# A change to a kernel

A Trainium2 kernel in raw Bass. Each change is traced through the code before it is run; then its result is given, and at the end why.

## The inputs

From the reference program:

~~~python
D_MODEL = 1024
BATCH = 1
SEQ = 256
DEPTH = 2
N_A_LAYERS = DEPTH // 2
N_B_LAYERS = DEPTH - N_A_LAYERS
CONV_WIDTH = 31
DIFF_HEADS = 8
DIFF_HEAD_DIM = 64
DIFF_V_DIM = 2 * DIFF_HEAD_DIM
ROT_DIM = DIFF_HEAD_DIM // 4
ROPE_THETA = 500000.0
Q_BLOCK = 128
MEM_TOKENS = 256
MEM_HEADS = 4
MEM_HEAD_DIM = D_MODEL // MEM_HEADS
FFN_HIDDEN = -(-(8 * D_MODEL) // (3 * 256)) * 256
RMS_EPS = 1e-6
LN_EPS = 1e-5
SUBLN_EPS = 1e-5
DEPTH_2 = 1
HEAD_DIM = 64
N_HEADS = D_MODEL // HEAD_DIM
NSA_HEADS = N_HEADS // 2
SWA_HEADS = N_HEADS - NSA_HEADS
NSA_KV = 2
NSA_GROUP = NSA_HEADS // NSA_KV
SWA_KV = 2
SWA_GROUP = SWA_HEADS // SWA_KV
MIX_WIDTH = (NSA_HEADS + SWA_HEADS) * HEAD_DIM
SWA_WINDOW = 128
NSA_WINDOW = 512
CMP_LEN = 32
CMP_STRIDE = 16
CMP_HIDDEN = 256
SLC_BLOCK = 64
SLC_TOPK = 16
NSA_BRANCHES = 3
BAND_QBLOCK = 128
SLC_QCHUNK = 64
D_FF = 2816
CONV_WIDTH_2 = 3
ROPE_THETA_2 = 10000.0
NEG = -1e30
BIG = 1e9
IN_WIDTH = int(sum(IN_SIZES))
def setup_inputs(seed=0):
    out = dict(first_inputs(seed))
    for name, value in second_inputs(seed + 1).items():
        if name != "x":
            out[name + "_2"] = value
    return out
def setup_inputs(seed=0):
    import zlib
    import numpy as np
    out = dict(_drawn_inputs(seed))
    spreads = {}
    factors = {'norm_mix': 3.047,
     'norm_mem': 8.0,
     'conv_b_pw1': 4.466,
     'conv_ln_b': 3.877,
     'kv_norm': 3.374,
     'diff_lambda_q1': 3.781,
     'diff_lambda_k1': 5.542,
     'diff_lambda_q2': 2.847,
     'diff_lambda_k2': 5.1,
     'diff_subln_g': 3.686,
     'swa_sinks_2': 4.062,
     'conv_b_2': 3.345}
    for name, (base, spread) in spreads.items():
        noise = np.random.default_rng([zlib.crc32(name.encode()), seed]).standard_normal(out[name].shape)
        drawn = base * np.exp(spread * noise) if base else spread * noise
        out[name] = __import__('jax').numpy.asarray(drawn.astype(out[name].dtype))
    for name, factor in factors.items():
        out[name] = (out[name] * factor).astype(out[name].dtype)
    return out
~~~

## The kernel

This version passes the check below. Parts that the changes do not touch are left out, as marked.

~~~python
import concourse.bass as bass
from concourse import mybir
from contextlib import ExitStack, contextmanager
import math
import numpy as np
F32 = mybir.dt.float32
F32R = mybir.dt.float32r
BF16 = mybir.dt.bfloat16
I32 = mybir.dt.int32
U32 = mybir.dt.uint32
ALU = mybir.AluOpType
ACT = mybir.ActivationFunctionType
AX_X = mybir.AxisListType.X
P = 128
D = 1024
S = 256
NT = S // P
DC = D // P
# ... lines 19 to 37 left out
RMS_EPS, LN_EPS, SUBLN_EPS = 1e-6, 1e-5, 1e-5
# ... lines 39 to 48 left out
T0, G0 = {}, {}
# ... lines 50 to 71 left out
        self.eng, self.sem, self.base, self.k, self.i, self.per = eng, sem, 0, 0, None, 0
    def link(self, ins):
        self.wait(self.mark(ins))
        return ins
    def mark(self, ins):
        ins.then_inc(self.sem, 1)
        self.k += 1
        return self.k
    def wait(self, k):
        at = self.base + k
        self.eng.wait_ge(self.sem, at if self.i is None else self.i * self.per + at)
    @contextmanager
    def loop(self, n, per, start=0):
        self.base += self.k
        self.k = 0
        if n - start == 1:
            yield start
            assert self.k == per, (self.k, per)
            self.base += per
        else:
            with self.eng.Fori(start, n) as i:
                self.i, self.per = i, per
                self.base -= start * per
                yield i
                assert self.k == per, (self.k, per)
                self.i = None
            self.base += n * per
        self.k = 0
@contextmanager
def loop(eng, n, start=0):
    if n - start == 1:
        yield start
    else:
        with eng.Fori(start, n) as i:
            yield i
class Steps:
    def __init__(self, sem, steps):
        self.sem, self.first, self.n = sem, {}, dict(steps)
        total = 0
        for name, n in steps:
            self.first[name] = total
            total += n
    def at(self, name, k=None):
        return self.first[name] + (self.n[name] if k is None else k)
def build(nc, weights, consts, x_in, mem_in, positions, out):
    ctx = ExitStack()
    with ctx:
        def sb(name, shape, dt=F32, where=ctx):
            return where.enter_context(nc.sbuf_tensor(name, shape, dt))
        def sem(name):
            return ctx.enter_context(nc.semaphore(name))
# ... lines 123 to 125 left out
        X = sb("X", [P, DC, S])
        SQ = sb("SQ", [P, DC, S])
# ... lines 128 to 131 left out
        cst = sb("cst", [P, NCONST])
        R = sb("R", [P, S])
        TG, TU = sb("TG", [P, 2, S + 2]), sb("TU", [P, 2, S + 2])
        SG = sb("SG", [P, 2, S])
# ... lines 136 to 145 stand in the diff
        gates = sb("gates", [P, NT, 24])
        HCm = sb("HCm", [P, 2, 2, 32])
        KCm, VCm = sb("KCm", [P, 16]), sb("VCm", [16, P])
        ident_b, causal_b, band_b = (sb(n, [P, P], BF16) for n in ("ident_b", "causal_b", "band_b"))
# ... lines 150 to 152 left out
        A = sb("A", [P, FC, S])
        Af = A[:, :, :].rearrange("p c s -> p (c s)")
        U = Af[:, 0:DC * (S + CONV - 1)].rearrange("p (c s) -> p c s", c=DC)
        UC = A[:, 10:18, :]
        FHf = FH[:, :, :].rearrange("p c s -> p (c s)")
        Ohi, Olo = FH[:, 0:8, :], FH[:, 8:16, :]
        V2 = Af[:, 16 * S:20 * S].rearrange("p (t n) -> p t n", t=NT)
# ... lines 160 to 164 left out
        acc = [ctx.enter_context(nc.psum_tensor(f"acc{j}", [P, 2, S], F32)) for j in range(2)]
        sc = ctx.enter_context(nc.psum_tensor("sc", [P, 4, 2 * S], F32))
        tp = ctx.enter_context(nc.psum_tensor("tp", [P, 2 * S], F32))
        st = ctx.enter_context(nc.psum_tensor("st", [P, 2 * S], F32))
        raw_loaded = [sem(f"raw_loaded{j}") for j in range(2)]
        cst_loaded, x_loaded, mem_loaded, pos_loaded = (sem(n) for n in ("cst_loaded", "x_loaded", "mem_loaded", "pos_loaded"))
# ... lines 171 to 177 stand in the diff
        consts_ready, conv_done, hid_ready, cmp_mm, cmp_ready = (sem(n) for n in ("consts_ready", "conv_done", "hid_ready", "cmp_mm", "cmp_ready"))
# ... lines 179 to 191 stand in the diff
                        ("z", 2), ("outn", 4), ("post", 4), ("up2", 11)])
# ... lines 193 to 198 stand in the diff
        ROTS = {"diffk": 4, "diffq": 4, "win": 7}
        ROT_SLOT = {"diffk": 8, "diffq": 0, "win": 0}
        KC_SLOT, Q_SLOT, KS_SLOT, KW_SLOT, KSW_SLOT, VC_SLOT = 0, 2, 10, 11, 12, 14
        def C(name, a=0, n=None):
            c0, width = C0[name]
            return cst[:, c0 + a:c0 + a + (width - a if n is None else n)]
        def mem_units(layer):
            units = []
            for h in range(MEM_HEADS):
                kv = 2 * DC + 8 * layer + 2 * h
# ... lines 209 to 327 left out
        def _(pe):
# ... lines 329 to 363 left out
            def stage(name, xhi, xlo, turned=False, source=None, norm_name=None, rotated=None):
                start = 0
                if source is not None:
# ... lines 367 to 369 left out
                    if h.n[source] == 4:
# ... lines 371 to 374 left out
                        for m in range(2):
                            mm = columns(0, xhi, xlo, m, range(6, KC), first=False, last=m == 1)
                    else:
                        pe.wait_ge(s_h, h.at(source))
                        for m in range(2):
                            mm = columns(0, xhi, xlo, m)
                    mm.then_inc(tile_done, 1)
                    if norm_name:
                        pe.wait_ge(s_sq, sq.at(SQ_OF[norm_name]))
                        norm_stats(norm_name)
# ... lines 385 to 392 stand in the diff
                for begin, end in ((start, NTILES[name] // 2),) if rotated is None else ((0, 1), (1, 2)):
                  with loop(pe, end, begin) as i:
                    for j in range(2):
                        tile_in(2 * i + (T0[name] + j))
                        pe.wait_ge(acc_free, 2 * i + (G0[name] + j + 1))
                        for m in range(2):
                            mm = columns(j, xhi, xlo, m, turned=turned)
# ... lines 400 to 404 left out
            def down(name, source):
                def group(i, g, follow=False):
                    pe.wait_ge(acc_free, 2 * i + (G0[name] + g + 1))
                    for part in range(3):
# ... lines 409 to 411 left out
                        for some in (ks[:4], ks[4:]):
                            if follow:
                                pe.wait_ge(s_h, h.at(source, some[-1] // 2 + 1))
                            for m in range(2):
                                for k in some:
                                    o = slice(m * P, (m + 1) * P)
                                    mm = three(acc[g][:, m, :], whi[j][:, k - 8 * part, o], wlo[j][:, k - 8 * part, o],
                                               FH[:, k, :], FL[:, k, :], m == k == 0, m == 1 and k == FC - 1)
                        mm.then_inc(tile_done, 1)
                group(0, 0, follow=True)
# ... lines 422 to 445 stand in the diff
                    if s in steps:
                        steps[s]()
                    if s < len(units):
# ... lines 449 to 451 left out
                        for m, (products, masks) in enumerate(u["S"]):
                            dst = sc[:, 2 * (n % 2) + m, :]
                            for k, (q, key) in enumerate(products):
                                mm = pe.matmul(dst[:, 0:u["keys"]], q, key, start=k == 0,
                                               stop=k == len(products) - 1 and not masks)
                            for k, (mask, c0, w) in enumerate(masks):
                                mm = pe.matmul(dst[:, c0:c0 + w], ident_b[:, :], mask if w < P else mask[:, :],
                                               start=False, stop=k == len(masks) - 1)
                        mm.then_inc(s_done, 1)
                    if 2 <= s < len(units) + 2:
# ... lines 462 to 465 left out
                        for m, c0, w, to in u["T"]:
                            mm = pe.transpose(tp[0:w, to:to + P], E[:, n % 3, m, c0:c0 + w], ident)
                        mm.then_inc(t_done, 1)
                    if s >= 3:
# ... lines 470 to 473 left out
                        for (rows, c0, w), v, (kn, p0, pw), first, last in u["PV"]:
                            dst = acc[g % 2][:, :, :].rearrange("p a b -> p (a b)")
                            mm = pe.matmul(dst[rows, c0:c0 + w], v, PT[0:kn, n % 2, p0:p0 + pw], start=first, stop=last)
# ... lines 477 to 481 left out
            wait_h("mem")
            stage("memk", H2hi, H2lo)
            def value_tile(k):
                tile_in(T0["memv"] + k)
                pe.wait_ge(acc_free, G0["memv"] + k + 1)
# ... lines 487 to 509 stand in the diff
                stage(f"memq{layer}", Hhi, Hlo, source=before, norm_name=f"mem{layer}")
                pe.wait_ge(acc_free, G0[f"attn_mem{layer}"] + 2)
                attention(f"attn_mem{layer}")
                stage(f"memo{layer}", Ohi, Olo, source=f"attn_mem{layer}")
                stage(f"gu{layer}", Hhi, Hlo, source=f"memo{layer}", norm_name=f"ffn{layer}")
                down(f"down{layer}", f"gu{layer}")
                if layer == 1:
# ... lines 517 to 522 stand in the diff
                attention("attn_diff")
                pe.wait_ge(s_sq, sq.at("attn_diff"))
                stats("sub", [(2 * hd + tt, [SQ[:, hd, :]], tt) for hd in range(DIFF_HEADS) for tt in range(NT)])
# ... lines 526 to 534 stand in the diff
                pe.wait_ge(acc_free, G0["cmp"] + kv + 1)
                for part in range(2):
                    tile_in(T0["cmp"] + 2 * kv + part)
                    for m in range(2):
                        for k in range(KC):
                            o = slice(m * P, (m + 1) * P)
                            z = [FHf[:, (2 * kv + l) * 480 + (8 * part + k) * 30:][:, 0:30] for l in range(2)]
                            mm = three(acc[kv][:, m, 0:30], whi[part][:, k, o], wlo[part][:, k, o], z[0], z[1],
                                       part == m == k == 0, part == m == 1 and k == KC - 1)
# ... lines 544 to 550 stand in the diff
                                  HCm[:, 0, m, hd * NCMP:(hd + 1) * NCMP], start=m == 0, stop=m == 1)
                for hd in range(2):
                    for m in range(2):
                        mm = pe.matmul(st[0:NCMP, P + 64 * hd:P + 64 * hd + 64], HCm[:, 1, m, hd * NCMP:(hd + 1) * NCMP],
                                       C("cmp_w2", 128 + 64 * m, 64), start=m == 0, stop=m == 1)
                mm.then_inc(cmp_mm, 1)
            pe.wait_ge(rot_used, ROT0["win"] + ROTS["win"])
            attention("attn_nsa", {4: compressed, 10: lambda: pe.wait_ge(cmp_ready, 1)})
            pe.wait_ge(s_sq, sq.at("attn_nsa"))
# ... lines 560 to 571 stand in the diff
            def split(load, j, done=None):
                act.wait_ge(raw_loaded[j], load)
# ... lines 574 to 577 left out
            def ahead(name, i, per, k, last=False):
                if not last:
                    t = T0[name] + k
                    split(16 * (per // 2) * i + 16 * (t // 2 + 2), k % 2, per * i + (t + 1))
# ... lines 582 to 589 left out
            def pair(t, c):
                return t[:, bass.ds(c, 2), :] if not isinstance(c, int) else t[:, c:c + 2, :]
# ... lines 592 to 689 left out
            def conv_products(i, base, b):
# ... lines 691 to 696 left out
                for k in range(CONV_ACT[b]):
# ... lines 698 to 701 left out
                    else:
                        src = U[:, bass.ds(c, 1), tap:tap + S].rearrange("p o s -> p (o s)")
# ... lines 704 to 719 left out
            with loop(act, 4) as i:
                for j in range(2):
                    ahead("memk", i, 2, j)
                    act.activation(pair(MKV, 4 * i + 2 * j), acc[j][:, :, :], ACT.Copy).then_inc(acc_free, 1)
                    conv_products(i, 3, j)
            def value_tile(k):
                ahead("memv", 0, 8, k)
                act.activation(pair(MKV, 2 * DC + 2 * k), acc[k % 2][:, :, :], ACT.Copy).then_inc(acc_free, 1)
            for k in (0, 1):
# ... lines 729 to 746 stand in the diff
                attention(f"attn_mem{layer}")
                residual(f"memo{layer}", 2, [(Hhi, f"g_ffn{layer}")])
                ffn(f"gu{layer}", ACT.Silu)
                if layer == 1:
# ... lines 751 to 756 left out
                for p in range(4):
                    act.wait_ge(s_given, given.at("sub", p + 1))
                    act.activation(Ohi[:, 2 * p:2 * p + 2, :], A[:, 2 * p:2 * p + 2, :], ACT.Copy,
                                   scale=gsub[:, 0:1]).then_inc(s_taken, 1)
# ... lines 761 to 788 left out
        def _(dve):
            ch = Chain(dve, dve_chain)
            link = ch.link
# ... lines 792 to 796 left out
            def ahead(name, i, per, k, last=False):
                if not last:
                    lower(k % 2, 2 * per * i + 2 * (T0[name] + k + 3))
            def tile(name, i, per, k):
                dve.wait_ge(tile_done, per * i + (T0[name] + k + 1))
            def col(name, c):
                return cst[:, bass.ds(c + C0[name][0], 1)] if not isinstance(c, int) else C(name, c, 1)
            def pair(t, c):
                return t[:, bass.ds(c, 2), :] if not isinstance(c, int) else t[:, c:c + 2, :]
            def both(ap):
                return ap.unsqueeze(1).broadcast_to((P, 2, S))
            def out_acc(ins):
                ins.then_inc(acc_free, 1)
            def lo_scaled(dst, src, hi, name, c):
                for k in range(2):
# ... lines 812 to 838 stand in the diff
                        for g in range(2):
                            def weights(ks):
# ... lines 841 to 867 left out
            def first_turn(eng_loop, norm_name):
                return ((0, 1), (1, eng_loop)) if norm_name and eng_loop > 1 else ((0, eng_loop),)
            def evacuate(name, i, j, ins, norm_name, more=None):
# ... lines 871 to 877 stand in the diff
                else:
                    out_acc(ins())
# ... lines 880 to 884 left out
            def rotate(before, name, i, j):
# ... lines 886 to 893 left out
                link(dve.tensor_tensor(out=turned, in0=sc[:, r % 2, :].rearrange("p (a b) -> p a b", a=2), in1=both(sin), op=ALU.mult))
                link(dve.tensor_tensor(out=q, in0=q, in1=both(cos), op=ALU.mult))
                dve.tensor_tensor(out=q, in0=q, in1=turned, op=ALU.add).then_inc(rot_used, 1)
# ... lines 897 to 903 stand in the diff
                                rotate(name, name, i, j)
                            elif before and j == 0:
                                rotate(before, name, i, j)
            def hidden_rest(name, i, src):
                dve.wait_ge(s_taken, 2 * i + taken.at(name, 2))
                dve.tensor_tensor(out=pair(FL, 2 * i), in0=src, in1=f(pair(FH, 2 * i)), op=ALU.subtract).then_inc(s_h, 1)
            def ffn(name, norm_name):
# ... lines 911 to 924 left out
            def short_conv(dst, src, c):
                before = [None, None]
                for tap in range(3):
                    for k in range(2):
# ... lines 929 to 932 left out
                        else:
                            ch.wait(before[k])
                            ins = dve.scalar_tensor_tensor(out=dst[:, k, :], in0=s_, scalar=w, in1=dst[:, k, :],
                                                           op0=ALU.mult, op1=ALU.add)
                        if tap < 2 or k == 0:
                            before[k] = ch.mark(ins)
                return ins
# ... lines 940 to 946 stand in the diff
                        def up_conv():
                            dve.wait_ge(acc_free, 2 * i + (G0[name] + 4))
                            ch.link(short_conv(up, TU, 4 * i + 2))
                        evacuate(name, i, 0, times_r(TG[:, :, 2:2 + S], 0), norm_name, gate_conv)
                        if start:
                            dve.wait_ge(s_given, 2 * i + given.at(name, 0))
# ... lines 953 to 956 left out
                        for k in range(2):
                            ins = dve.scalar_tensor_tensor(out=up[:, k, :], in0=up[:, k, :], scalar=col("cb2", 4 * i + (2 + k)),
# ... lines 959 to 962 left out
            def attention(name, steps={}):
                units, u0 = ATTN[name], U0[name]
                for s in range(len(units) + 6):
# ... lines 966 to 974 left out
                            link(dve.scalar_tensor_tensor(out=mx[:, r, :], in0=mx[:, r, :], scalar=u["scale"], in1=sinks,
                                                          op0=ALU.mult, op1=ALU.max))
# ... lines 977 to 979 left out
                            dve.tensor_scalar(nb[:, r, :], mx[:, r, :], -u["scale"], None, op0=ALU.mult).then_inc(nb_ready, 1)
                    if 1 <= s <= len(units):
# ... lines 982 to 1002 left out
                        if kind == "diff":
                            link(ins)
                            ins = dve.scalar_tensor_tensor(out=e[0], in0=e[1], scalar=rr[:, 1:2], in1=e[0],
# ... lines 1006 to 1031 left out
            dve.tensor_copy(ident_b[:, :], C("ident"))
# ... lines 1033 to 1066 left out
            def conv_chunk(i, base, between):
# ... lines 1068 to 1071 left out
                dst, before = [at(UC), dve_sum], [None, None]
                for tap in range(CONV - sum(CONV_ACT)):
# ... lines 1074 to 1082 left out
                    else:
                        ch.wait(before[k])
                        ins = dve.scalar_tensor_tensor(out=dst[k], in0=taps(tap), scalar=w, in1=dst[k], op0=ALU.mult, op1=ALU.add)
                    before[k] = ch.mark(ins)
                ch.wait(before[0])
                ch.link(dve.tensor_tensor(out=dst[0], in0=dst[0], in1=dst[1], op=ALU.add))
                dve.wait_ge(conv_share, i + (base + 2))
# ... lines 1090 to 1098 stand in the diff
                        dve.wait_ge(acc_free, 2 * i + (G0["pw1"] + 4))
                        dve.wait_ge(s_taken, i + taken.at("pw1", 1))
                        for k in range(2):
                            dve.scalar_tensor_tensor(out=U[:, bass.ds(2 * i + k, 1), CONV - 1:CONV - 1 + S].rearrange("p o s -> p (o s)"),
                                                     in0=TG[:, k, 2:2 + S], scalar=col("b_pw1", 4 * i + k), in1=SG[:, k, :],
                                                     op0=ALU.add, op1=ALU.mult).then_inc(u_ready, 1)
# ... lines 1105 to 1108 left out
                    else:
                        second_tile()
                        gated()
# ... lines 1112 to 1146 stand in the diff
                                rotate(before, name, i, j)
# ... lines 1148 to 1170 stand in the diff
                    dve.tensor_tensor(out=q, in0=sc[:, p, :].rearrange("p (a b) -> p a b", a=2), in1=q, op=ALU.mult).then_inc(s_given, 1)
                for p in range(4):
                    dve.wait_ge(s_taken, taken.at("sub", p + 1))
# ... lines 1174 to 1180 stand in the diff
                for p in range(4):
                    dve.wait_ge(s_taken, taken.at(name, p + 1))
                    lo_scaled(pair(dst, 2 * p), pair(src, 2 * p), pair(hi, 2 * p), gain, 2 * p).then_inc(s_h, 1)
            norm("final")
            for c in range(DC):
                ins = dve.scalar_tensor_tensor(out=X[:, c, :], in0=X[:, c, :], scalar=C("g_final", c, 1), in1=R[:, :],
                                               op0=ALU.mult, op1=ALU.mult)
# ... lines 1188 to 1194 stand in the diff
                if kv:
                    dve.wait_ge(s_h, h.at("z", kv))
                    dve.wait_ge(acc_free, G0["win"] + 8 + 2)
                z = ZT.rearrange("p (j h c) -> p j h c", j=16, h=2)
                for hd in range(2):
                    for half in range(2):
                        rows = slice(64 * half, 64 * half + 64)
                        for jh in range(2):
                            at = (slot0 + hd) * S + half + 16 * jh
                            src = Af[rows, at:at + 16 * NCMP].rearrange("p (c j two) -> p j c two", j=8, two=2)[:, :, :, 0]
# ... lines 1205 to 1213 stand in the diff
                dve.wait_ge(s_given, given.at("z", kv + 1))
                dve.wait_ge(s_taken, taken.at("z", kv + 1))
                dve.tensor_tensor(out=FHf[:, (2 * kv + 1) * 480:(2 * kv + 2) * 480], in0=ZT,
                                  in1=f(FHf[:, 2 * kv * 480:(2 * kv + 1) * 480]), op=ALU.subtract).then_inc(s_h, 1)
# ... lines 1218 to 1222 left out
            def compressed():
                dve.wait_ge(cmp_mm, 1)
                dve.tensor_copy(KCm[:, 0:NCMP], st[:, 0:NCMP])
# ... lines 1226 to 1233 stand in the diff
                o = pair(A, Q_SLOT + 2 * p)
# ... lines 1235 to 1241 stand in the diff
                for c in range(DC):
                    link(dve.scalar_tensor_tensor(out=M2[:, c, :], in0=M2[:, c, :], scalar=C(gain, c, 1), in1=R[:, :],
                                                  op0=ALU.mult, op1=ALU.mult))
                    if c % 2:
                        dve.tensor_tensor(out=pair(X, c - 1), in0=pair(X, c - 1), in1=pair(M2, c - 1), op=ALU.add).then_inc(done, 1)
            add_normed("g_post2", s_given)
# ... lines 1248 to 1254 stand in the diff
            add_normed("g_fpost2", x_final)
def column_tile(w, cols, k0=0):
    part = w[k0:k0 + KC * P][:, cols]
# ... lines 1258 to 1276 left out
        for layer in range(2):
            plain(w[name][layer])
    plain(w["conv_w_pw2"][0])
    for layer in range(2):
# ... lines 1281 to 1291 left out
    win = w["w_in_2"][0]
    at = np.cumsum([0, 512, 128, 128, 128, 128, 128, 128, 24, 512, 128, 128])
    q_n, k_c, v_c, k_s, v_s, k_w, v_w, g_n, q_w, k_sw, v_sw = (int(a) for a in at[:-1])
    pairs = [hd for c in range(4) for hd in (c, 4 + c)]
    both = lambda c: column_tile(win, rng(c, 64) * 2 + rng(c + 64, 64) * 2)
# ... lines 1297 to 1306 left out
    for kv in range(2):
# ... lines 1308 to 1358 left out
    for tt in range(NT):
# ... lines 1360 to 1384 left out
~~~

## The check

Each version is built for the chip and then run in the instruction-level simulator with its race detector on. The run must end, and the outputs must be finite and agree with the reference within bounds. A version can fail by a data race, a semaphore race, a deadlock, NaN or inf, wrong values, a read of memory that it has not written, or a refusal by the build. The simulator fills memory that was never written with NaN and refuses most reads of bytes that still belong to an earlier tile. The race detector takes semaphore waits and drains, with what follows from them, as order. Queue order serves between TensorE's matmuls and transposes, except in the row-tile case below; on another engine it does not order a compute instruction's write after an earlier compute instruction's read, whatever the distance. It also counts as data races, when nothing orders them, two engines on one PSUM bank and 32-partition quadrant, reads included; two matmuls from different row tiles of one tiling mode into one bank and quadrant; and two Pool instructions in which different Q7 cores both read or both write the same 16 partitions, the cores being counted from each operand's start partition. A wait on an engine's compute instruction covers its earlier compute instructions. Most reads of SBUF or PSUM bytes last written under another tensor's name are refused, padding included.

## Change 1, to the kernel above

~~~diff
--- before.py
+++ after.py
@@ -136,10 +136,10 @@
         E = sb("E", [P, 3, 2, S])
         PT = sb("PT", [P, 2, 2 * S])
         rope_c, rope_s = sb("rope_c", [P, S]), sb("rope_s", [P, S])
-        ones = sb("ones", [P, 1])
-        rt = sb("rt", [P, 15, 16])
-        nw = sb("nw", [P, 4, 16])
-        nwi = sb("nwi", [P, 16], I32)
+        ones = sb("ones", [P, P])
+        rt = sb("rt", [P, 4, 16])
+        nw = sb("nw", [P, 3, S])
+        nwi = sb("nwi", [P, S], I32)
         mx, nb, sm, rs = (sb(n, [P, 2, 2]) for n in ("mx", "nb", "smx", "rs"))
         sk, ske = sb("skm", [P, 2, 2]), sb("ske", [P, 2, 2])
         lam, gsub = sb("lamt", [P, 4]), sb("gsub", [P, 1])
@@ -171,7 +171,8 @@
         hi_out, lo_dve, lo_pool = sem("hi_out"), sem("lo_dve"), sem("lo_pool")
         tile_done, acc_free = sem("tile_done"), sem("acc_free")
         s_given, s_taken, s_sq, s_h = sem("given"), sem("taken"), sem("sq_ready"), sem("h_ready")
-        stat_ready, rt_ready, spread_ready, spread_used = (sem(n) for n in ("stat_ready", "rt_ready", "spread_ready", "spread_used"))
+        stat_ready, rt_ready, spread_ready, st_used = (sem(n) for n in ("stat_ready", "rt_ready", "spread_ready", "st_used"))
+        tokens_ready = sem("tokens_ready")
         s_done, nb_ready, exp_done, p_ready = sem("s_done"), sem("nb_ready"), sem("exp_done"), sem("p_ready")
         t_done, pt_ready, pv_done = sem("t_done"), sem("pt_ready"), sem("pv_done")
         rot_ready, rot_used = sem("rot_ready"), sem("rot_used")
@@ -179,13 +180,13 @@
         x_final, out_done, u_ready = sem("x_final"), sem("out_done"), sem("u_ready")
         prod_ready, prod_used, conv_share = sem("prod_ready"), sem("prod_used"), sem("conv_share")
         dve_chain, act_chain, pool_chain = sem("dve_chain"), sem("act_chain"), sem("pool_chain")
-        given = Steps(s_given, [("lam", 1), ("rope", 1), ("ln_sq", 1), ("ln", 4), ("gu0", 11), ("sub", 4), ("gu1", 11),
+        given = Steps(s_given, [("lam", 1), ("rope", 1), ("ln_sq", 4), ("ln", 4), ("gu0", 11), ("sub", 4), ("gu1", 11),
                                 ("final", 4), ("z", 2), ("outn", 4), ("post", 4), ("up2", 22)])
         taken = Steps(s_taken, [("x0", 1), ("mem", 1), ("lam", 1), ("rope", 1), ("pw1", 4), ("ln", 4), ("pw2", 4),
                                 ("attn_mem0", 4), ("memo0", 4), ("gu0", 22), ("down0", 4), ("sub", 4), ("diffo", 4),
                                 ("attn_mem1", 4), ("memo1", 4), ("gu1", 22), ("final", 4), ("z", 2), ("gates", 1),
                                 ("outn", 4), ("post", 4), ("up2", 22)])
-        sq = Steps(s_sq, [("mix0", 1), ("ln", 1), ("pw2", 4), ("memo0", 4), ("down0", 4), ("attn_diff", 8), ("diffo", 4),
+        sq = Steps(s_sq, [("mix0", 1), ("ln", 4), ("pw2", 4), ("memo0", 4), ("down0", 4), ("attn_diff", 8), ("diffo", 4),
                           ("memo1", 4), ("down1", 4), ("final", 4), ("attn_nsa", 8), ("wout", 4), ("post", 4), ("down2", 4)])
         h = Steps(s_h, [("x0", 1), ("mem", 1), ("ln", 4), ("pw2", 4), ("attn_mem0", 4), ("memo0", 4), ("gu0", 11),
                         ("down0", 4), ("sub", 4), ("diffo", 4), ("attn_mem1", 4), ("memo1", 4), ("gu1", 11), ("final", 4),
@@ -193,6 +194,7 @@
         NORMS = ["mix0", "ln_mu", "ln_var", "mem0", "ffn0", "attn1", "sub", "mem1", "ffn1", "final", "pre2", "out2",
                  "post2", "fpre2", "fpost2"]
         N0 = {name: k for k, name in enumerate(NORMS)}
+        RT = {"sub": 0, "out2": 1, "attn1": 2, "pre2": 3}
         SQ_OF = {"mix0": "mix0", "mem0": "pw2", "ffn0": "memo0", "attn1": "down0", "mem1": "diffo", "ffn1": "memo1",
                  "pre2": "final", "fpre2": "post"}
         ROT0 = {"diffk": 0, "diffq": 4, "win": 8}
@@ -385,8 +387,6 @@
                     tile_in(T0[name] + 1)
                     pe.wait_ge(acc_free, G0[name] + 2)
                     columns(1, xhi, xlo, 0)
-                    if norm_name:
-                        spread(norm_name)
                     columns(1, xhi, xlo, 1).then_inc(tile_done, 1)
                     if name in ROT0:
                         turn_back(name, name, 0, 1)
@@ -422,24 +422,34 @@
                 group(0, 1)
                 for g in range(2):
                     group(1, g)
+            def norm_stats(name, src=SQ, ready=None):
+                if N0[name] > 0:
+                    pe.wait_ge(st_used, N0[name])
+                for k in range(DC):
+                    if ready:
+                        ready(k)
+                    mm = pe.matmul(st[:, 0:S], ones[:, :], src[:, k, :], start=k == 0, stop=k == DC - 1)
+                mm.then_inc(stat_ready, 1)
+            def norm(name, before):
+                norm_stats(name, SQ, lambda k: pe.wait_ge(s_sq, sq.at(before, k // 2 + 1)) if k % 2 == 0 else None)
+            def to_tokens(name):
+                pe.wait_ge(st_used, N0[name] + 1)
+                pe.wait_ge(acc_free, G0[{"attn1": "diffk", "pre2": "win"}[name]] + 3)
+                for tt in range(NT):
+                    mm = pe.matmul(st[:, tt:tt + 1], R[0:1, tt * P:(tt + 1) * P], ones[0:1, 0:1], start=True, stop=True)
+                mm.then_inc(tokens_ready, 1)
             def stats(name, jobs):
-                if N0[name] > 0:
-                    pe.wait_ge(spread_used, N0[name])
+                pe.wait_ge(st_used, N0[name])
                 for col, chunks, tt in jobs:
                     for n, ap in enumerate(chunks):
                         mm = pe.matmul(st[:, col:col + 1], ap[:, tt * P:(tt + 1) * P], ones[:, 0:1],
                                        start=n == 0, stop=n == len(chunks) - 1)
                 mm.then_inc(stat_ready, 1)
-            def spread(name, jobs=None):
-                pe.wait_ge(rt_ready, N0[name] + 1)
-                for col, dst in jobs or [(tt, st[:, tt * P:(tt + 1) * P]) for tt in range(NT)]:
-                    mm = pe.matmul(dst, rt[:, N0[name], col:col + 1].broadcast_to((P, P)), ident, start=True, stop=True)
+            def spread(name, jobs):
+                pe.wait_ge(rt_ready, RT[name] + 1)
+                for col, dst in jobs:
+                    mm = pe.matmul(dst, rt[:, RT[name], col:col + 1].broadcast_to((P, P)), ident, start=True, stop=True)
                 mm.then_inc(spread_ready, 1)
-            def norm_stats(name, src=SQ):
-                stats(name, [(tt, [src[:, k, :] for k in range(DC)], tt) for tt in range(NT)])
-            def norm(name, src=SQ):
-                norm_stats(name, src)
-                spread(name)
             def attention(name, steps={}):
                 units, u0 = ATTN[name], U0[name]
                 for s in range(len(units) + 3):
@@ -487,23 +497,12 @@
                 for m in range(2):
                     mm = columns(k % 2, H2hi, H2lo, m, turned=True)
                 mm.then_inc(tile_done, 1)
-            value_tile(0)
-            value_tile(1)
-            pe.wait_ge(spread_used, N0["ln_mu"])
-            for k in range(DC):
-                pe.wait_ge(conv_done, 1 + k + 1)
-                for tt in range(NT):
-                    mm = pe.matmul(st[:, tt:tt + 1], UC[:, k, tt * P:(tt + 1) * P], ones[:, 0:1],
-                                   start=k == tt == 0, stop=k == DC - 1 and tt == NT - 1)
-            mm.then_inc(stat_ready, 1)
-            value_tile(2)
-            spread("ln_mu")
+            for k in (0, 1, 2):
+                value_tile(k)
+            norm_stats("ln_mu", UC, lambda k: pe.wait_ge(conv_done, 1 + k + 1))
             value_tile(3)
-            pe.wait_ge(s_sq, sq.at("ln"))
-            norm_stats("ln_var")
-            value_tile(4)
-            spread("ln_var")
-            for k in (5, 6, 7):
+            norm("ln_var", "ln")
+            for k in (4, 5, 6, 7):
                 value_tile(k)
             stage("pw2", Ohi, Olo, source="ln")
             for layer, before in ((0, "pw2"), (1, "diffo")):
@@ -517,6 +516,7 @@
                     break
                 stage("diffk", Hhi, Hlo, source="down0", norm_name="attn1")
                 stage("diffq", H2hi, H2lo, rotated="diffk")
+                to_tokens("attn1")
                 stage("diffv", Hhi, Hlo, turned=True, rotated="diffq")
                 pe.wait_ge(acc_free, G0["attn_diff"] + 2)
                 pe.wait_ge(rot_used, ROT0["win"])
@@ -526,9 +526,9 @@
                 spread("sub", [(2 * hd + tt, sc[:, hd // 2, (hd % 2) * S + tt * P:][:, 0:P])
                                for hd in range(DIFF_HEADS) for tt in range(NT)])
                 stage("diffo", Ohi, Olo, source="sub")
-            pe.wait_ge(s_sq, sq.at("down1"))
-            norm("final")
+            norm("final", "down1")
             stage("win", Hhi, Hlo, source="final", norm_name="pre2")
+            to_tokens("pre2")
             stage("winv", Hhi, Hlo, turned=True)
             for kv in range(2):
                 pe.wait_ge(s_h, h.at("z", kv + 1))
@@ -544,7 +544,7 @@
                     mm.then_inc(tile_done, 1)
             def compressed():
                 pe.wait_ge(hid_ready, 2)
-                pe.wait_ge(spread_used, N0["pre2"] + 1)
+                pe.wait_ge(st_used, N0["pre2"] + 1)
                 for hd in range(2):
                     for m in range(2):
                         pe.matmul(st[64 * hd:64 * hd + 64, 0:NCMP], C("cmp_w2", 64 * m, 64),
@@ -560,12 +560,10 @@
             stats("out2", [(2 * b + tt, [SQ[:, 4 * b + k, :] for k in range(4)], tt) for b in range(2) for tt in range(NT)])
             spread("out2", [(2 * b + tt, sc[:, 0, b * S + tt * P:][:, 0:P]) for b in range(2) for tt in range(NT)])
             stage("wout", Ohi, Olo, source="outn")
-            pe.wait_ge(s_sq, sq.at("wout"))
-            norm("post2")
+            norm("post2", "wout")
             stage("up2", Hhi, Hlo, source="post", norm_name="fpre2")
             down("down2", "up2")
-            pe.wait_ge(s_sq, sq.at("down2"))
-            norm("fpost2")
+            norm("fpost2", "down2")
         @block.scalar
         def _(act):
             ac = Chain(act, act_chain)
@@ -729,18 +727,18 @@
                 value_tile(k)
                 conv_products(0, 7, k)
             value_tile(2)
-            act.wait_ge(s_given, given.at("ln_sq"))
-            act.activation(SQ[:, :, :], UC, ACT.Square).then_inc(s_sq, 1)
-            for k in (3, 4, 5):
-                value_tile(k)
+            for p in range(4):
+                act.wait_ge(s_given, given.at("ln_sq", p + 1))
+                act.activation(pair(SQ, 2 * p), pair(UC, 2 * p), ACT.Square).then_inc(s_sq, 1)
+            value_tile(3)
             for p in range(4):
                 act.wait_ge(s_given, given.at("ln", p + 1))
                 for c in range(2 * p, 2 * p + 2):
-                    ln = ac.mark(act.activation(SQ[:, c, :], UC[:, c, :], ACT.Silu, scale=C("ln_g", c, 1), bias=C("ln_b", c, 1)))
-                if p % 2:
-                    value_tile(6 + p // 2)
-                ac.wait(ln)
+                    ac.link(act.activation(SQ[:, c, :], UC[:, c, :], ACT.Silu, scale=C("ln_g", c, 1), bias=C("ln_b", c, 1)))
                 act.activation(Ohi[:, 2 * p:2 * p + 2, :], SQ[:, 2 * p:2 * p + 2, :], ACT.Copy).then_inc(s_taken, 1)
+                if p != 2:
+                    value_tile((4, 5, None, 6)[p])
+            value_tile(7)
             residual("pw2", 2, [(Hhi, "g_mem0")])
             for layer in range(2):
                 plain(f"memq{layer}")
@@ -812,27 +810,25 @@
                     ins = dve.scalar_tensor_tensor(out=dst[:, k, :], in0=src[:, k, :], scalar=col(name, c + k),
                                                    in1=f(hi[:, k, :]), op0=ALU.mult, op1=ALU.subtract)
                 return ins
-            def rsqrt(name, n, div, eps):
+            def inverse_root(name, n, div, eps, dst):
                 dve.wait_ge(stat_ready, N0[name] + 1)
-                v, y, a, b = (nw[:, q, 0:n] for q in range(4))
-                link(dve.tensor_scalar(v, st[:, 0:n], 1.0 / div, eps, op0=ALU.mult, op1=ALU.add))
+                v, y, a = (nw[:, q, 0:n] for q in range(3))
+                dve.tensor_scalar(v, st[:, 0:n], 1.0 / div, eps, op0=ALU.mult, op1=ALU.add).then_inc(st_used, 1)
+                dve.wait_ge(st_used, N0[name] + 1)
                 link(dve.tensor_scalar(nwi[:, 0:n], v.bitcast(I32), 1, None, op0=ALU.logical_shift_right))
                 link(dve.tensor_scalar(y.bitcast(I32), nwi[:, 0:n], -1, 0x5F3759DF, op0=ALU.mult, op1=ALU.add))
                 for step in range(3):
-                    dst = y if step < 2 else rt[:, N0[name], 0:n]
                     link(dve.scalar_tensor_tensor(out=a, in0=y, scalar=-0.5, in1=v, op0=ALU.mult, op1=ALU.mult))
-                    link(dve.tensor_tensor(out=b, in0=a, in1=y, op=ALU.mult))
-                    ins = dve.scalar_tensor_tensor(out=dst, in0=b, scalar=1.5, in1=y, op0=ALU.add, op1=ALU.mult)
+                    link(dve.tensor_tensor(out=a, in0=a, in1=y, op=ALU.mult))
+                    ins = dve.scalar_tensor_tensor(out=y if step < 2 else dst, in0=a, scalar=1.5, in1=y, op0=ALU.add, op1=ALU.mult)
                     if step < 2:
                         link(ins)
-                ins.then_inc(rt_ready, 1)
-            def take_spread(name):
-                dve.wait_ge(spread_ready, N0[name] + 1)
-                dve.tensor_copy(R[:, :], st[:, 0:S]).then_inc(spread_used, 1)
-                dve.wait_ge(spread_used, N0[name] + 1)
-            def norm(name):
-                rsqrt(name, NT, D, RMS_EPS)
-                take_spread(name)
+                return ins
+            NORM_LINKS = 2 + 3 * 3
+            def norm(name, eps=RMS_EPS):
+                link(inverse_root(name, S, D, eps, R[:, :]))
+            def norm_columns(name, n, div, eps):
+                inverse_root(name, n, div, eps, rt[:, RT[name], 0:n]).then_inc(rt_ready, 1)
             def residual(name, per, outs, last_stage=False):
                 for start, stop in ([(0, 2)] if not last_stage else [(0, 1), (1, 2)]):
                     with loop(dve, stop, start) as i:
@@ -871,7 +867,7 @@
                 tile(name, i, 2, j)
                 if norm_name and j == 0 and isinstance(i, int) and i == 0:
                     ahead(name, i, 2, j)
-                    take_spread(norm_name)
+                    norm(norm_name)
                     out_acc(ins())
                     if more:
                         more()
@@ -897,7 +893,8 @@
             def project(name, dst, norm_name=None, before=None):
                 turns = first_turn(NTILES[name] // 2, norm_name or name in ROT0)
                 for start, stop in turns:
-                    with ch.loop(stop, 0 if name not in ROT0 else 4 if start or before else 2, start) as i:
+                    links = (0 if name not in ROT0 else 4 if start or before else 2) + (0 if start or not norm_name else NORM_LINKS)
+                    with ch.loop(stop, links, start) as i:
                         for j in range(2):
                             evacuate(name, i, j, times_r(pair(dst, 4 * i + 2 * j), j), norm_name)
                             if name in ROT0 and (start or j):
@@ -940,7 +937,7 @@
             def conv_ffn(name, norm_name):
                 up = E[:, 1, :, :]
                 for start, stop in first_turn(11, norm_name):
-                    with ch.loop(stop, 5 + 6, start) as i:
+                    with ch.loop(stop, 5 + 6 + (0 if start else NORM_LINKS), start) as i:
                         def gate_conv():
                             dve.wait_ge(acc_free, 2 * i + (G0[name] + 3))
                             short_conv(E[:, 0, :, :], TG, 4 * i).then_inc(s_given, 1)
@@ -1090,9 +1087,8 @@
                 dve.tensor_tensor(out=dst[0], in0=dst[0], in1=pool_sum[:, 0, :], op=ALU.add).then_inc(conv_done, 1)
                 dve.wait_ge(conv_done, i + (base + 2))
             links = CONV - sum(CONV_ACT) + 1
-            rsqrt("mix0", NT, D, RMS_EPS)
             for start, stop in first_turn(4, "mix0"):
-                with ch.loop(stop, links if start else 0, start) as i:
+                with ch.loop(stop, links if start else NORM_LINKS, start) as i:
                     def second_tile():
                         evacuate("pw1", i, 1, times_r(TU[:, :, 2:2 + S], 1), "mix0")
                     def gated():
@@ -1112,35 +1108,37 @@
             with ch.loop(4, links) as i:
                 conv_chunk(i, 3, {tap: (lambda k=k: ahead("memk", i, 2, k)) for k, tap in enumerate((4, 15))})
             conv_chunk(0, 7, {tap: (lambda k=k: ahead("memv", 0, 8, k)) for k, tap in enumerate((4, 15))})
+            ahead("memv", 0, 8, 2)
             dve.wait_ge(stat_ready, N0["ln_mu"] + 1)
-            dve.tensor_scalar(rt[:, N0["ln_mu"], 0:NT], st[:, 0:NT], 1.0 / D, None, op0=ALU.mult).then_inc(rt_ready, 1)
-            ahead("memv", 0, 8, 2)
-            take_spread("ln_mu")
-            all8 = lambda ap: ap.unsqueeze(1).broadcast_to((P, DC, S))
-            dve.tensor_tensor(out=UC, in0=UC, in1=all8(R[:, :]), op=ALU.subtract).then_inc(s_given, 1)
+            for p in range(4):
+                u = pair(UC, 2 * p)
+                ins = dve.scalar_tensor_tensor(out=u, in0=both(st[:, 0:S]), scalar=-1.0 / D, in1=u, op0=ALU.mult, op1=ALU.add)
+                ins.then_inc(s_given, 1)
+            dve.wait_ge(s_given, given.at("ln_sq"))
+            dve.sem_inc(st_used, 1)
             ahead("memv", 0, 8, 3)
-            rsqrt("ln_var", NT, D, LN_EPS)
-            ahead("memv", 0, 8, 4)
-            take_spread("ln_var")
-            dve.wait_ge(s_given, given.at("ln_sq"))
+            norm("ln_var", LN_EPS)
             for p in range(4):
-                dve.tensor_tensor(out=UC[:, 2 * p:2 * p + 2, :], in0=UC[:, 2 * p:2 * p + 2, :], in1=both(R[:, :]), op=ALU.mult)\
-                    .then_inc(s_given, 1)
-            ahead("memv", 0, 8, 5)
+                dve.tensor_tensor(out=pair(UC, 2 * p), in0=pair(UC, 2 * p), in1=both(R[:, :]), op=ALU.mult).then_inc(s_given, 1)
             for p in range(4):
-                if p % 2:
-                    ahead("memv", 0, 8, 6 + p // 2)
+                if p < 3:
+                    ahead("memv", 0, 8, 4 + p)
                 dve.wait_ge(s_taken, taken.at("ln", p + 1))
                 dve.tensor_tensor(out=Olo[:, 2 * p:2 * p + 2, :], in0=SQ[:, 2 * p:2 * p + 2, :],
                                   in1=f(Ohi[:, 2 * p:2 * p + 2, :]), op=ALU.subtract).then_inc(s_h, 1)
+            ahead("memv", 0, 8, 7)
             residual("pw2", 2, [(Hhi, Hlo, "g_mem0")])
+            def to_tokens(name):
+                dve.wait_ge(tokens_ready, RT[name] - 1)
+                link(dve.tensor_copy(rt[:, RT[name], 0:NT], st[:, 0:NT]))
             def values(name, dst, norm_name, before):
+                to_tokens(norm_name)
                 for start, stop in ((0, 1), (1, 2)):
                     with loop(dve, stop, start) as i:
                         for j in range(2):
                             tile(name, i, 2, j)
                             for tt in range(NT):
-                                ins = dve.tensor_scalar(dst(i, j, tt), acc[j][:, tt, :], rt[:, N0[norm_name], tt:tt + 1], None, op0=ALU.mult)
+                                ins = dve.tensor_scalar(dst(i, j, tt), acc[j][:, tt, :], rt[:, RT[norm_name], tt:tt + 1], None, op0=ALU.mult)
                             out_acc(ins)
                             ahead(name, i, 2, j)
                             if start == j == 0:
@@ -1148,23 +1146,20 @@
             def slot(t, c):
                 return t[:, bass.ds(c, 1), :].rearrange("p o s -> p (o s)") if not isinstance(c, int) else t[:, c, :]
             for layer in range(2):
-                rsqrt(f"mem{layer}", NT, D, RMS_EPS)
                 project(f"memq{layer}", A, f"mem{layer}")
                 dve.wait_ge(acc_free, G0[f"attn_mem{layer}"] + 2)
                 attention(f"attn_mem{layer}")
                 residual(f"memo{layer}", 2, [(Hhi, Hlo, f"g_ffn{layer}")])
-                rsqrt(f"ffn{layer}", NT, D, RMS_EPS)
                 ffn(f"gu{layer}", f"ffn{layer}")
                 if layer == 1:
                     break
                 residual("down0", 6, [(Hhi, Hlo, "g_kv"), (H2hi, H2lo, "g_mix1")])
-                rsqrt("attn1", NT, D, RMS_EPS)
                 project("diffk", A[:, 8:16, :], "attn1")
                 project("diffq", A[:, 0:8, :], before="diffk")
                 values("diffv", lambda i, j, tt: slot(MKV, 4 * i + (2 * DC + 2 * j + tt)), "attn1", "diffq")
                 attention("attn_diff")
-                rsqrt("sub", 16, P, SUBLN_EPS)
-                dve.wait_ge(spread_ready, N0["sub"] + 1)
+                norm_columns("sub", 16, P, SUBLN_EPS)
+                dve.wait_ge(spread_ready, RT["sub"] + 1)
                 dve.wait_ge(acc_free, G0["attn_diff"] + 8 + 2)
                 for p in range(4):
                     q = A[:, 2 * p:2 * p + 2, :]
@@ -1174,7 +1169,6 @@
                     q = slice(2 * p, 2 * p + 2)
                     dve.scalar_tensor_tensor(out=Olo[:, q, :], in0=A[:, q, :], scalar=gsub[:, 0:1], in1=f(Ohi[:, q, :]),
                                              op0=ALU.mult, op1=ALU.subtract).then_inc(s_h, 1)
-                dve.sem_inc(spread_used, 1)
                 residual("diffo", 2, [(Hhi, Hlo, "g_mem1")])
             residual("down1", 6, [])
             def lower_chunks(name, dst, src, hi, gain):
@@ -1188,7 +1182,6 @@
                 if c % 2:
                     ins.then_inc(s_given, 1)
             lower_chunks("final", Hlo, X, Hhi, "g_pre2")
-            rsqrt("pre2", NT, D, RMS_EPS)
             project("win", A, "pre2")
             dve.wait_ge(rot_used, ROT0["win"] + 1)
             for kv, slot0 in enumerate((KC_SLOT, VC_SLOT)):
@@ -1205,9 +1198,11 @@
                             pe_ = C("pe", 16 * kv + 8 * jh, 8)[rows, :].unsqueeze(2).broadcast_to((64, 8, NCMP))
                             ins = dve.tensor_tensor(out=z[rows, 8 * jh:8 * jh + 8, hd, :], in0=src, in1=pe_, op=ALU.add)
                 ins.then_inc(s_given, 1)
+                if kv == 0:
+                    to_tokens("pre2")
                 tile("winv", 0, 2, kv)
                 for tt in range(NT):
-                    ins = dve.tensor_scalar(V2[:, tt, kv * S:(kv + 1) * S], acc[kv][:, tt, :], rt[:, N0["pre2"], tt:tt + 1],
+                    ins = dve.tensor_scalar(V2[:, tt, kv * S:(kv + 1) * S], acc[kv][:, tt, :], rt[:, RT["pre2"], tt:tt + 1],
                                             None, op0=ALU.mult)
                 out_acc(ins)
                 ahead("winv", 0, 2, kv)
@@ -1226,8 +1221,8 @@
                 dve.tensor_copy(VCm[0:NCMP, :], st[0:NCMP, P:2 * P]).then_inc(cmp_ready, 1)
             dve.wait_ge(s_taken, taken.at("gates"))
             attention("attn_nsa", {7: compressed})
-            rsqrt("out2", 4, D // 2, RMS_EPS)
-            dve.wait_ge(spread_ready, N0["out2"] + 1)
+            norm_columns("out2", 4, D // 2, RMS_EPS)
+            dve.wait_ge(spread_ready, RT["out2"] + 1)
             dve.wait_ge(acc_free, G0["attn_nsa"] + 8 + 2)
             for p in range(4):
                 b = p // 2
@@ -1235,7 +1230,6 @@
                 dve.tensor_tensor(out=o, in0=both(sc[:, 0, b * S:(b + 1) * S]), in1=o, op=ALU.mult)\
                     .then_inc(s_given, 1)
             lower_chunks("outn", Olo, A[:, Q_SLOT:Q_SLOT + 8, :], Ohi, "g_out2")
-            dve.sem_inc(spread_used, 1)
             residual("wout", 2, [])
             norm("post2")
             def add_normed(gain, done):
@@ -1248,7 +1242,6 @@
             lower_chunks("post", Hlo, X, Hhi, "g_fpre2")
             dve.memset(TG[:, :, 0:2], 0.0)
             link(dve.memset(TU[:, :, 0:2], 0.0))
-            rsqrt("fpre2", NT, D, RMS_EPS)
             conv_ffn("up2", "fpre2")
             residual("down2", 6, [], last_stage=True)
             norm("fpost2")
~~~

### Trace

1. Hunks in order.
 - Buffers: `ones` becomes [P,P], `rt` [P,4,16], `nw` [P,3,S], `nwi` [P,S].
 - Semaphores: `spread_used` gives way to `st_used`; `tokens_ready` is new. Steps: `ln_sq` 1→4, sq `ln` 1→4. `RT` is a new index map.
 - PE: `stage` loses the spread. `norm_stats` uses `ones[:, :]` as stationary and writes `st[:, 0:S]`. `to_tokens` is new. `stats`/`spread` remain for sub and out2. The value tiles are reordered, and norms wait pair by pair.
 - ACT: four pair squares; silu and value tiles reinterleaved.
 - DVE: `inverse_root` works on 256 columns and writes R. `norm` moves inside `evacuate`, and link counts grow. The LayerNorm mean is subtracted straight from `st`. `values` and winv read `rt` through `to_tokens`.

2. Space. Per partition: `ones` +508, `rt` −704, `nw` +2816, `nwi` +960, so +3580 bytes. The total cannot be formed because declarations are left out, and the growth is small.

3. Does the all-ones matmul give the right thing? `pe.matmul(st[:, 0:S], ones[:, :], src[:, k, :], ...)` gives out[m, s] = sum over p of src[p,k,s], accumulated over k=0..7 and the same on every partition. R[p,s] then holds the token's inverse root directly, which replaces the old spread. N=256 fp32 is 1 KiB of st's one 2 KiB bank. The memset of `ones` is in left-out lines; nothing printed shows a narrower fill.

4. Link count. `inverse_root` links the shift and the add (2). Steps 0 and 1 link three each (6), and step 2 links two (2). `norm` links the return (1). Sum 11; `NORM_LINKS = 2 + 3 * 3` = 11.
 - memq: turns (0,1),(1,2), with per 11 then 0.
 - diffk: one rotation in the first turn, 2+11, then 4.
 - pw1: 11 in turn 0, then `links`. up2: 11+11, then 11.
 - In a one-trip turn `yield start` gives int 0, so the guard `isinstance(i, int) and i == 0` fires once. In (1,2) i is 1, so it does not fire. The body of `ffn` is left out.

5. Does `inverse_root` race with itself? The v write increments `st_used`, and DVE waits `N0+1` before the shift reads v. a is updated in place after a link, and y in place with a link. The last write goes to R. Earlier DVE reads of R (the times-R evacuations and multiplies) come before the links, and a wait on an engine's compute instruction covers its earlier compute instructions. The next norm's v write follows the linked reads of v.

6. `st_used` values. Each `inverse_root` adds one and ln_mu adds one through `sem_inc`.
 - mix0 takes it to 1, ln_mu 2, ln_var 3, mem0 4, ffn0 5, attn1 6, sub 7, mem1 8 ... out2 12, post2 13, fpre2 14, fpost2 15.
 - PE waits N0: ln_mu ≥1, ln_var ≥2, mem0 ≥3, sub ≥6, fpost2 ≥14. All match.
 - The `sem_inc` is a sequencer operation and could run early. `dve.wait_ge(s_given, given.at("ln_sq"))` in front of it holds it until the four st reads complete.

7. Mean subtraction. in0 is `both(st[:, 0:S])` in PSUM and in1 is UC in SBUF, so there is only one PSUM tensor, which the Trainium skill's PSUM page permits for VectorE. The value is UC − sum/1024. Is PE still in the bank? `stat_ready` ≥2 rides on the last of the eight matmuls, and the next PE write to st waits `st_used` ≥2.

8. LayerNorm buffers. ACT squares pair p after `given.at("ln_sq", p + 1)`. PE reads chunks 2p and 2p+1 after `sq.at("ln", p+1)`. DVE's multiply of UC follows stat_ready of ln_var, hence all the squares. ACT's silu overwrites SQ only after `given.at("ln", ...)`, hence after PE's reads. Ordered throughout.

9. Can the new value-tile order deadlock? Tile k needs ahead(k−2) from ACT and DVE, and the evacuation of k−2.
 - PE v2: DVE ahead 0 sits inside conv_chunk 7, and ACT has run value 0. It does not need ln_mu.
 - DVE ahead 2 needs ACT's split after v2, which PE issues before ln_mu. v3 needs ahead 1, which is done. ACT squares come before value 3, and they need only the subtraction.
 - DVE ahead 3 needs ACT value 3; v3 precedes ln_var on PE.
 - p=0: ACT silu, taken 1, value 4; DVE ahead 4. p=1: value 5 and ahead 5. p=2: ACT runs no tile, but DVE's ahead 6 waits for value 6, which ACT runs at p=3. ACT's p=2 and p=3 need only ln givens 3 and 4, issued in the earlier loop, and PE v6 needs ahead 4. Progress holds.
 - Last: v7 needs ahead 5; DVE ahead 7 follows ACT value 7. No cycle.

10. Norm inside `evacuate`: DVE now waits for the tile first. PE signals tile 0, then runs `norm_stats`, then tile 1, which needs `acc_free` G0+2 from the preceding stage's release. No wait on the norm itself precedes stat_ready.

11. `to_tokens`. PE waits `st_used` N0+1 (v has been read), then `acc_free` G0[diffk]+3. Other lines show the offset of two: `conv_ffn` waits G0+3 before it reads the first evacuated tile. So +3 means tile 0 has been released, and its DVE instruction comes after the linked R write.
 - The operands are R[0:1, 128 columns] and ones[0:1,0:1]: K=1, output [128,1], start partition 0 in both. The result st[m,tt] = R[0, tt·128+m] is the token's value.
 - Two start flags in one bank clear bits, not data, and nothing accumulates.
 - Does a K=1 row tile race with the 128-row matmuls in st? The earlier group is separated by st_used; the next (sub) follows through DVE. Both token matmuls are in one row tile.

12. DVE waits `RT[name] - 1`: attn1 gives 1, pre2 gives 2, matching the counts. It then copies st[:, 0:2] to rt with a link. Can a later PE write of st overtake the copy?
 - sub: attention follows `acc_free` G0["attn_diff"]+2, which DVE releases in diffv after the copy.
 - pre2: `compressed` waits only `st_used` 11, which is early, but also `hid_ready` 2. That needs the second compression, which needs s_h z 2, written by DVE after kv 0's copy. Ordered.
 - R is rewritten by mem1 only after DVE has waited `tokens_ready`.

13. `rt_ready` and `spread_ready` now count only sub (1) and out2 (2), which matches RT+1. The dropped `sem_inc(spread_used)` guarded st, not sc; sc is reused by attn_mem1 after DVE's memq1 evacuation, which lies behind its sc reads. stats out2 in st follows `cmp_ready`, behind DVE's two copies.

14. Gates. They need the token scale too, and their code is left out. V2 has 512 columns for three 128-wide values, so 24 gate columns fit among those scaled by `rt[:, RT["pre2"], ...]`; no printed reader of the old index remains.

15. Weighing. No fault follows from the printed lines. The riskiest new access is PE's read of R and write of st in `to_tokens`; `pe.wait_ge(acc_free, ... + 3)`, with the DVE `tokens_ready` wait, closes it. Left-out lines (the `ones` fill, `ffn`) hold the residual risk. The forecast is a pass.

Verdict before the run: it passes the check (chance of passing: 80 in 100).

### Result

The version failed with a semaphore race.

~~~text
SemaphoreRace: DVE (I-10063) increments semaphore 110:acc_free from 26 to 27 and is not ordered after PE (I-1003)'s wait for it >= 26, which can be met by Activation (I-7470) (incremented it to 26) and also by this update: on hardware the wait may pass after either.
~~~

## Trying a fix

PE waits `acc_free` >= 26 and Activation made it 26, but DVE's step to 27 is ordered neither after that wait nor after Activation's step. With 8 tiles each for pw1, memk and memv, and likely two counts to start with, 26 is Activation's release in `value_tile(7)`, PE waits it for pw2's second tile, and 27 is DVE's release of pw2's first. Of `acc_free` that first tile needs only 25, from value tile 6; it also waits for the fourth `s_h` of "ln". The change put `value_tile(7)` behind the fourth `s_taken`, so no chain orders 26 before 27; DVE's `ahead("memv", 0, 8, 7)` likely follows only the split. Before, `value_tile(7)` preceded that copy. The repair must put the release before an event DVE awaits: the fourth copy already is one.

~~~diff
--- before.py
+++ after.py
@@ -736,8 +736,10 @@
                 for c in range(2 * p, 2 * p + 2):
                     ac.link(act.activation(SQ[:, c, :], UC[:, c, :], ACT.Silu, scale=C("ln_g", c, 1), bias=C("ln_b", c, 1)))
+                if p == 3:
+                    value_tile(6)
+                    value_tile(7)
                 act.activation(Ohi[:, 2 * p:2 * p + 2, :], SQ[:, 2 * p:2 * p + 2, :], ACT.Copy).then_inc(s_taken, 1)
-                if p != 2:
-                    value_tile((4, 5, None, 6)[p])
-            value_tile(7)
+                if p < 2:
+                    value_tile(4 + p)
             residual("pw2", 2, [(Hhi, "g_mem0")])
             for layer in range(2):
~~~

DVE waits for the fourth copy before its last "ln" increment of `s_h`, so its step to 27 now follows Activation's step to 26. All counts stay. The new risk is a deadlock: value tiles 6 and 7 need DVE's ahead 4 and 5, which precede its waits for the second and third copies, and ahead 6 needs only value 6's split. No cycle appears. Left-out Pool code and faults hidden behind this one remain. Chance of passing: 82 in 100.

The patched version passed the check.

The run confirms that releasing value tile 7 before the fourth copy closes the race; the patched version was not run on a chip. The patch cures the fault. It gives up the fourth copy running ahead of value tiles 6 and 7; tile 6 moves only to keep tile order. In the forecast, "must" is too strict: ordering DVE's step to 27 after PE's wait would serve too. DVE's ahead 4 and 5 stand directly before its waits for the first and second copies, so the argument against a deadlock holds. The starting count and the split were flagged as likely; `G0`, `lower` and the body of DVE's `residual` stand in left-out lines too.

## Why change 1 failed

An increment that a wait does not count, but that could meet it in place of one it counts, must be ordered after that wait, or after the increments it counts; the message's words "can be met by ... also by this update" name that rule. Program order in ACT's old loop, together with DVE's wait for the fourth copy, gave the second. On the chip an early pass could go wrong: the Trainium skill's PSUM page says a TensorE write against a ScalarE read in one bank and quadrant raises an error and returns wrong data.

The trace in hindsight. Step 9 visited the moved tiles but tested them only for deadlock. Its words "DVE ahead 7 follows ACT value 7" are too strong: ACT's `value_tile` calls `ahead("memv", 0, 8, k)` first and evacuates afterwards, so handing over the split half orders nothing after the `act.activation(...)` that increments `acc_free`.

Step 10 took "`acc_free` G0+2 from the preceding stage's release" as given. It did not ask who else adds to that semaphore where evacuation passes from ACT (memv) to DVE (pw2).

Step 6 checked increments against waits for `st_used`; the same check on `acc_free` was missing. Step 15's "No fault follows from the printed lines" was therefore too strong: the moved value tile and PE's wait for `G0[name] + 2` are both printed.

Step 11's "v has been read" is also wrong, though the failure does not turn on it: the increment of `st_used` rides on the instruction that reads `st` and writes v, so the wait shows that `st` has been read.

To carry over. When two engines increment one counting semaphore and a change moves an increment, check for each wait that every increment it does not count is still ordered after that wait, or after the increments that it counts. The place to look first is where evacuations pass from one engine to another. A handover made earlier in the same helper is not that order.
